# A change to a kernel

A Trainium2 kernel in raw Bass. Each change is traced through the code before it is run; then its result is given, and at the end why.

## The inputs

From the reference program:

~~~python
D_MODEL = 1024
BATCH = 1
SEQ = 256
DEPTH = 1
HEAD_DIM = 64
FOX_HEADS = 8
SWA_HEADS = 8
SWA_KV_HEADS = 2
SWA_GROUP = SWA_HEADS // SWA_KV_HEADS
WINDOW = 128
Q_BLOCK = 128
ROPE_THETA = 10000.0
N_GROUPS = 8
EXPERTS_PER_GROUP = 8
N_EXPERTS = N_GROUPS * EXPERTS_PER_GROUP
TOP_K = 2
D_EXPERT = D_MODEL // 2
MOE_BLOCK = 128
EPS = 1e-6
FOX_W = FOX_HEADS * HEAD_DIM
SWA_W = SWA_HEADS * HEAD_DIM
SWA_KV_W = SWA_KV_HEADS * HEAD_DIM
IN_SPLITS = (FOX_W, FOX_W, FOX_W, FOX_HEADS, SWA_W, SWA_KV_W, SWA_KV_W, D_MODEL, D_MODEL)
N_IN = sum(IN_SPLITS)
SPLIT_POINTS = tuple(int(v) for v in np.cumsum(IN_SPLITS)[:-1])
DEPTH_2 = 2
N_MIXERS = 2
N_MIX_HEADS = 12
W_MIX = N_MIX_HEADS * HEAD_DIM
N_MEM_HEADS = 4
W_MEM = N_MEM_HEADS * HEAD_DIM
N_MEM = 256
GMLP_CHUNK = 128
MOBA_BLOCK = 256
MOBA_TOPK = 3
MOBA_Q_BLOCK = 64
D_FF = int(math.ceil(8 * D_MODEL / 3 / 256) * 256)
ALPHA = (2.0 * DEPTH_2) ** 0.25
BETA = (8.0 * DEPTH_2) ** -0.25
LN_EPS = 1e-5
def setup_inputs(seed=0):
    out = dict(first_inputs(seed))
    for name, value in second_inputs(seed + 1).items():
        if name != "x":
            out[name + "_2"] = value
    return out
def setup_inputs(seed=0):
    import zlib
    import numpy as np
    out = dict(_drawn_inputs(seed))
    spreads = {}
    factors = {'b_gate': 4.441,
     'attn_sinks': 3.377,
     'b_group': 3.717,
     'b_expert': 4.104,
     'a_ln_v_g_2': 94.012,
     'a_ln_v_b_2': 94.418,
     'a_b_s_2': 9.187,
     'mem_2': 2.851,
     'w_mem_kv_2': 2.765}
    for name, (base, spread) in spreads.items():
        noise = np.random.default_rng([zlib.crc32(name.encode()), seed]).standard_normal(out[name].shape)
        drawn = base * np.exp(spread * noise) if base else spread * noise
        out[name] = __import__('jax').numpy.asarray(drawn.astype(out[name].dtype))
    for name, factor in factors.items():
        out[name] = (out[name] * factor).astype(out[name].dtype)
    return out
~~~

## The kernel

This version passes the check below. Parts that the changes do not touch are left out, as marked.

~~~python
import math
import numpy as np
import concourse.bass as bass
from concourse import mybir
F32 = mybir.dt.float32
F32R = mybir.dt.float32r
I32 = mybir.dt.int32
U32 = mybir.dt.uint32
ALU = mybir.AluOpType
ACT = mybir.ActivationFunctionType
X = mybir.AxisListType.X
P = 128
D = 1024
S = 256
KT = D // P
# ... lines 16 to 20 left out
EARLY = 44352
# ... lines 22 to 36 left out
class Signal:
# ... lines 38 to 40 left out
        self.at = {}
    def up(self, *points, by=1):
        self.n += by
        for point in points:
            self.at[point] = self.n
        return self.sem, by
    def of(self, point):
        return self.sem, self.at[point] if Signal.counted else self.at.get(point, 0)
    def now(self):
        return self.sem, self.n
    counted = False
class Blank:
    def then_inc(self, *a):
        return self
# ... lines 55 to 57 left out
class Lane:
# ... lines 59 to 61 left out
    def wait_ge(self, sem, value):
        if value > self.seen.get(sem.name, 0):
            self.seen[sem.name] = value
            if self.eng is not None:
                self.eng.wait_ge(sem, value)
# ... lines 67 to 100 left out
class Memory:
# ... lines 102 to 109 left out
        self.base = (self.nc.sbuf_base + 31) // 32 * 32
        self.sb("arena", ARENA)
        self.top = 0
    def region(self, name, n, at=None, dt=F32):
        if name not in self.views:
            if at is not None:
                self.top = at
            o = self.top
            self.top += n
            assert self.top <= ARENA, (name, self.top)
            self.views[name] = self.nc.alloc_sbuf_tensor_at(name, [P, n], dt, offset=self.base + 4 * o)[:, :]
        return self.views[name]
# ... lines 122 to 128 left out
class Bank:
    def __init__(self, t, was):
        self.t, self.was = t, was
class Psum:
# ... lines 133 to 136 left out
    def take(self, key, signal, point, hold=False):
        i = self.free.pop(0)
        was = self.emptied[i]
        self.emptied[i] = (signal, point)
        if not hold:
            self.free.append(i)
        self.where[key] = i
        return Bank(self.tensors[i], was[0].of(was[1]) if was else (signal.sem, 0))
# ... lines 145 to 150 left out
    def of(self, key):
        return self.tensors[self.where[key]]
# ... lines 153 to 158 left out
def cols(w, at, n=S):
# ... lines 160 to 164 left out
class Weights:
# ... lines 166 to 170 left out
        self.at = 0
# ... lines 172 to 193 left out
    def get(self, pe, view=None):
        i = self.at
        self.at += 1
        if i >= self.split:
            pe.wait_ge(*self.s_lo.of(i))
        view = view or self.chunks[i][0]
        return view(self.hi_[i % NB]), view(self.lo_[i % NB]), i
class Stream:
# ... lines 202 to 218 left out
    def lower_first(self, dve, half, signal):
        k = slice(half * (KT * S // 2), (half + 1) * (KT * S // 2))
# ... lines 221 to 230 left out
    def get(self, pe, lower=None):
        i = self.at
        self.at += 1
        pe.wait_ge(*(lower or self.s_lo).of(i))
        view = self.chunks[i][0]
        return view(self.hi[i % NH]), view(self.lo[i % NRAW]), i
# ... lines 237 to 245 left out
class Put:
    def __init__(self, first, dst, after=()):
        self.first, self.dst, self.after = first, dst, after
    def at(self, h0, nh, qt):
        return (slice(None), slice(self.first + h0 // 2, self.first + (h0 + nh) // 2), slice(qt * P, (qt + 1) * P))
def pair(t):
    return [w.rearrange("p (c s) -> p c s", s=S) for w in t]
def rows64(i):
    return slice(64 * i, 64 * i + 64)
def by_parity(n):
    return [list(range(0, n, 2)), list(range(1, n, 2))]
def memory_map(nc):
# ... lines 258 to 269 left out
    region = m.region
# ... lines 271 to 275 left out
    big_at = [EARLY, 0, m.free] + [i * SLOT for i in range(1, NS - 2)]
    assert EARLY + SLOT <= late
    m.big = [region(f"big{i}", SLOT, at) for i, at in enumerate(big_at)]
# ... lines 279 to 284 left out
    at = m.top
    m.oT = [region(f"oT{i}", KT * S, at - 2 * KT * S if i == 0 else None, F32R) for i in range(2)]
    at = m.top
# ... lines 288 to 295 left out
    at = m.top
# ... lines 297 to 301 left out
    m.vrow_a, m.vrow = region("vrow_a", P), region("vrow", P)
    assert m.top <= EARLY
    m.xn = region("xn", 2 * D, at)
    m.xn3 = m.xn.rearrange("p (t d) -> p t d", t=2)
    m.rot, m.ck = m.wsT[:, 0:2 * 640], m.kvmem[:, :]
    m.ckv = m.ck.rearrange("p (h s) -> p h s", h=8)
    m.xr = region("xr", 2 * D, free_m)
    m.memT = region("memT", KT * S)
    m.sel = [region(f"sel{i}", S) for i in range(2)]
    m.gsel = [region(f"gsel{i}", S) for i in range(2)]
    m.gselT = [region(f"gselT{i}", S) for i in range(2)]
    m.h2T = region("h2T", 2 * D)
    m.h2T4 = m.h2T.rearrange("p (t c s) -> p t c s", t=2, c=KT)
    m.xT_e = [region(f"xe{i}", KT * P, m.top - 2 * D if i == 0 else None) for i in range(2)]
    m.junk = region("junk", D)
    m.sil, m.gp, m.gT = region("sil", 512, m.top - D), region("gp", 512), region("gT", 512)
    m.yy = region("yy", 2 * D)
    m.ys = [m.yy[:, i * D:(i + 1) * D] for i in range(2)]
    m.lg = region("lg", 2 * 72)
    m.zb = region("zb", 2 * D)
    m.rr = region("rr", 1280)
    assert m.top <= EARLY
    m.z3 = m.zb.rearrange("p (t d) -> p t d", t=2)
    half = KT * S
    m.raw_b_at = [SLOT + i * half for i in range(NRAW - 1)] + [m.free]
    m.raw_b = [region(f"raw_b{i}", half, at) for i, at in enumerate(m.raw_b_at)]
    m.lo_b = [region(f"lo_b{i}", half, at, F32R) for i, at in enumerate(m.raw_b_at)]
# ... lines 329 to 334 stand in the diff
    m.osb_b = [region(f"o_b{i}", 512) for i in range(2)]
    m.qmT = region("qmT", 2 * S)
    assert m.top <= m.free
    side = free_m + 4 * D
    m.uT = region("uT", 6 * S, side)
    m.gb = [region(f"gb{i}", D) for i in range(2)]
    m.lvg, m.lvb = region("lvg", WM, side + 6 * S), region("lvb", WM, side + 6 * S + D)
    mix = side + 6 * S + 2 * D
    m.vg, m.vh = region("vg", 2 * WM, mix), region("vh", 2 * WM)
    m.g_fin = m.zb[:, 0:D]
# ... lines 345 to 350 stand in the diff
    return m
class Signals:
    def __init__(self, nc):
        self.nc, self.by_name, self.round_end = nc, {}, None
        self.ring_a = [Signal(nc, f"s_a_ring{i}") for i in range(NR)]
        self.ring_m = [Signal(nc, f"s_m_ring{i}") for i in range(NS + 1)]
        self.ring_b = [Signal(nc, f"s_b_ring{i}") for i in range(NRAW)]
    def __getitem__(self, name):
        if name not in self.by_name:
            self.by_name[name] = Signal(self.nc, f"s_{name}")
        return self.by_name[name]
    def in_round(self):
        return [s for n, s in self.by_name.items() if n[0:2] in ("m_", "r_")] + self.ring_m
    def restart(self):
        for s in [*self.by_name.values(), *self.ring_a, *self.ring_m, *self.ring_b]:
            s.n = 0
class Attention:
    def __init__(self, s, tag, buf, jobs, base, n_out, hold=0):
        self.jobs, self.base, self.hold = jobs, base, hold
        self.p, self.pt, self.o = buf
        self.units = [(job, hs) for job in jobs for hs in job.units]
        self.out_at = {}
        for job in jobs:
            for k in range(len(job.groups)):
                self.out_at[job.name, k] = n_out + len(self.out_at)
        self.end, self.n_out = base + len(self.units), n_out + len(self.out_at)
# ... lines 377 to 390 left out
def pe_attend(pe, ps, a, ident, fill):
    for step in [*a.steps(), len(a.units) + 4]:
        if step % 2 == 0 and step < len(a.units):
            two = a.units[step:step + 2]
            bs = [ps.take(("score", a.base + step + i), *((a.s_exps if job.mask is None else a.s_masked), a.base + step + i))
                  for i, (job, _) in enumerate(two)]
# ... lines 397 to 401 left out
            for i in range(len(two[0][1])):
                parts = [job.score(hs[i], job.qt, w) for _, hs in two]
                for k in range(len(parts[0])):
                    for b, part in zip(bs, parts):
                        pe.wait_ge(*b.was)
                        last = pe.matmul(b.t[:, i * w:(i + 1) * w], part[k][0], part[k][1],
                                         start=(k == 0), stop=(k == len(part) - 1))
            last.then_inc(*a.s_score.up(a.base + step))
        for go in fill.get(step, ()):
            go()
        if 0 <= step - 2 < len(a.units):
# ... lines 413 to 415 left out
            b = ps.take(("p", a.base + u), a.s_p_out, a.base + u)
            pe.wait_ge(*b.was)
# ... lines 418 to 421 left out
        for job, k in a.ripe(step):
            h0, nh = job.groups[k]
            n = a.out_at[job.name, k]
            b = ps.take(("o turned", n), a.s_o_lo, n)
            pe.wait_ge(*b.was)
# ... lines 427 to 430 left out
        if 0 <= step - 3 < len(a.units):
# ... lines 432 to 434 left out
            for i, h in enumerate(hs):
                k = h // PER_BANK
                n = a.out_at[job.name, k]
                if ("o", n) not in job.opened:
                    job.opened[("o", n)] = ps.take(("o", n), a.s_o_out, n, hold=True)
                    pe.wait_ge(*job.opened[("o", n)].was)
# ... lines 441 to 449 left out
def act_attend(act, ps, a, fill):
    for step in [*a.steps(), len(a.units) + 4]:
        if step % 2 == 0 and step < len(a.units):
            for u in range(step, min(step + 2, len(a.units))):
# ... lines 454 to 462 left out
                for i, h in enumerate(hs):
# ... lines 464 to 469 left out
        for go in fill.get(step, ()):
            go()
        for job, k in a.ripe(step):
            h0, nh = job.groups[k]
            n = a.out_at[job.name, k]
            h3, _ = pair(job.put.dst)
# ... lines 476 to 478 left out
def dve_attend(dve, ps, a, fill):
    for step in [*a.steps(), len(a.units) + 4]:
        if step % 2 == 0 and step < len(a.units):
            for u in range(step, min(step + 2, len(a.units))):
# ... lines 483 to 486 left out
                pick = slice(hs[0], hs[-1] + 1, hs[1] - hs[0])
                nm = job.nm[:, pick]
                dve.wait_ge(*a.s_score.of(a.base + u // 2 * 2))
                if job.mask is None:
                    dve.tensor_reduce(nm, s3, X, ALU.max, negate=True).then_inc(*a.s_masked.up(("max", a.base + u)))
                    dve.wait_ge(*a.s_masked.now())
                    dve.tensor_scalar(nm, nm, SCALE, None, ALU.mult).then_inc(*a.s_peak.up(a.base + u))
                else:
                    if u >= 4:
                        dve.wait_ge(*a.s_p_turned.of(a.base + u - 4))
                    dve.scalar_tensor_tensor(p3, s3, SCALE, job.mask.unsqueeze(1).broadcast_to([P, nh, w]), ALU.mult,
                                             ALU.add).then_inc(*a.s_masked.up(a.base + u))
                    dve.wait_ge(*a.s_masked.now())
                    if job.sinks is None:
                        dve.tensor_reduce(nm, p3, X, ALU.max, negate=True).then_inc(*a.s_peak.up(a.base + u))
                    else:
                        dve.tensor_reduce(nm, p3, X, ALU.max, negate=True).then_inc(*a.s_masked.up(("max", a.base + u)))
# ... lines 504 to 506 left out
                        if a.last(u):
                            dve.wait_ge(*a.s_peak.now())
                            dve.tensor_tensor(job.rc, job.sinks[:, 0:job.heads], job.nm, ALU.add).then_inc(
                                *a.s_sink.up(a.base + u))
        for go in fill.get(step, ()):
# ... lines 512 to 520 left out
        for job, k in a.ripe(step):
            h0, nh = job.groups[k]
            n = a.out_at[job.name, k]
            h3, l3 = pair(job.put.dst)
# ... lines 525 to 530 left out
        if 0 <= step - 3 < len(a.units) and a.last(step - 3):
# ... lines 532 to 535 left out
            if job.sinks is not None:
                dve.tensor_tensor(job.sm, job.sm, rc, ALU.add).then_inc(*a.s_masked.up(("sum", a.base + u)))
# ... lines 538 to 541 left out
            for k, (h0, nh) in enumerate(job.groups):
# ... lines 543 to 549 left out
class Program:
# ... lines 551 to 559 left out
        self.ps = Psum(m.banks)
# ... lines 561 to 593 left out
    def sp_first(self):
# ... lines 595 to 610 left out
        for dst, src in ((m.wr3[:, :, 0:8], T["w_group"][0].rearrange("(p c) n -> p c n", c=KT)),
# ... lines 612 to 615 left out
            sp.dma_start(dst, src).then_inc(*s["router"].up("all", by=16))
# ... lines 617 to 675 left out
        for w, n, base in ((m.iota32, 32, -FAR), (m.iota64, 64, 0)):
# ... lines 677 to 695 left out
    def across(self, w, src, name, evicted, ready):
        pe = self.pe
        wh, wl, i = w.get(pe)
        sh, sl = pair(src)
        b = self.ps.take(name, evicted, name)
        pe.wait_ge(*b.was)
        for c in range(KT):
            pe.wait_ge(*ready[0].of((ready[1], c // 2)))
            for j in range(2):
                n = slice(j * P, (j + 1) * P)
                last = pe.mm3(b.t[:, j * S:(j + 1) * S], wh[:, c, n], wl[:, c, n], sh[:, c, :], sl[:, c, :],
                              c + j == 0, c + j == KT)
        last.then_inc(*w.s_used.up(i, name))
    def down(self, w, src, name, evicted, ready):
        pe = self.pe
        wh, wl, i = w.get(pe)
        sh, sl = pair(src)
        b = self.ps.take(name, evicted, name)
        pe.wait_ge(*b.was)
        for c in range(KT):
            pe.wait_ge(*ready[0].of((ready[1], c // 2)))
            for t in range(2):
                at = slice(t * P, (t + 1) * P)
                last = pe.mm3(b.t[:, t * S:(t + 1) * S], sh[:, c, at], sl[:, c, at], wh[:, c, :], wl[:, c, :],
                              c + t == 0, c + t == KT)
        last.then_inc(*w.s_used.up(i, name))
    def onto(self, w, banks, src, name, emptied, ready, c0, begin, end, tag=None, between=None):
        pe = self.pe
        wh, wl, i = w.get(pe)
# ... lines 725 to 727 left out
        for c, t, h in order:
            if len(banks) < 4:
                banks.append(self.ps.take((name, len(banks)), emptied, (name, len(banks)), hold=True))
                pe.wait_ge(*banks[-1].was)
            for signal, point in ready(c):
                pe.wait_ge(*signal.of(point))
            n, half = slice(t * P, (t + 1) * P), slice(h * 512, (h + 1) * 512)
            last = pe.mm3(banks[2 * t + h].t[:, :], sh[:, c0 + c, n], sl[:, c0 + c, n], wh[:, c, half], wl[:, c, half],
# ... lines 736 to 743 left out
    def pe_first(self):
        pe, ps, m, s, w = self.pe, self.ps, self.m, self.s, self.w_a
        b = ps.take("an", s["vec"], "attn")
# ... lines 747 to 749 left out
        bs = [ps.take(("xn", c), s["hT"], ("w", c // 2)) for c in range(0, KT, 2)]
        for t in range(2):
            pe.wait_ge(*s["xn"].of(t))
            for c in range(0, KT, 2):
                b3 = bs[c // 2].t[:, :].rearrange("p (c s) -> p c s", c=2)
# ... lines 755 to 760 left out
        for n in ("q0", "q1"):
            self.across(w, m.hT, n, s["evicted"], hT)
        b = ps.take("vec", s["vec"], "all")
        pe.wait_ge(*b.was)
        pe.wait_ge(*s["vrow"].of("all"))
        pe.transpose(b.t[:, 0:88], m.vrow[0:88, :], m.ident[0:88, 0:88]).then_inc(*s["vec_turned"].up("all"))
        for n in ("k0", "k1"):
            self.across(w, m.hT, n, s["evicted"], hT)
        for n in ("v0", "v1"):
            self.down(w, m.hT, n, s["evicted"], hT)
        wh, wl, i = w.get(pe)
        sh, sl = pair(m.hT)
        for t in range(2):
            b = ps.take(("pf", t), s["evicted"], ("pf", t))
            pe.wait_ge(*b.was)
            for c in range(KT):
                at = slice(t * P, (t + 1) * P)
                last = pe.mm3(b.t[:, 0:264], sh[:, c, at], sl[:, c, at], wh[:, c, :], wl[:, c, :], c == 0, c == KT - 1)
# ... lines 779 to 781 left out
        def gate(i):
            return lambda: self.across(w, m.hT, ("gate", i), s["evicted"], hT)
        gate(0)()
        b = ps.take("forget", s["forget"], "all")
        pe.wait_ge(*b.was)
# ... lines 787 to 796 left out
        def turn_rotated():
            for t in range(2):
                b = ps.take(("rot", t), s["rot_out"], t)
                pe.wait_ge(*b.was)
# ... lines 801 to 804 left out
            b = ps.take(("rot", "k"), s["rot_out"], "k")
            pe.wait_ge(*b.was)
# ... lines 807 to 810 left out
        def onward(k, i):
            wh, wl, chunk = w.get(pe, by_four)
            pe.wait_ge(*s["o_lo"].of(("swa1" if k else "fox1", 0)))
            for j in range(0, 4, 2):
                b = ps.take(("on", k, i, j), s["gated"], ("read", k, i, j))
                pe.wait_ge(*b.was)
                for h in range(2):
                    n = slice((j + h) * P, (j + h + 1) * P)
                    for c in range(4):
                        last = pe.mm3(b.t[:, h * S:(h + 1) * S], wh[:, c, n], wl[:, c, n], oh3[:, 4 * k + c, :],
# ... lines 821 to 829 left out
        def turn_x(t):
            pe.wait_ge(*s["x_attended"].of(("x1", 2 * t + 1)))
            xk = m.x3[:, t, :].rearrange("p (n k) -> p k n", k=8)
            for h in range(2):
                b = ps.take(("h2", t, h), self.copied(t, h), (t, h))
                pe.wait_ge(*b.was)
# ... lines 836 to 838 left out
        def logits(t, h):
            if h == 0:
                b = ps.take(("logits", t), s["route"], ("lg", t))
                pe.wait_ge(*b.was)
# ... lines 843 to 858 left out
        bs = [ps.take(("mem", c), s["memT"], c) for c in range(0, KT, 2)]
        for t in range(2):
            pe.wait_ge(*s["mem"].of("all"))
            for c in range(0, KT, 2):
                pe.wait_ge(*bs[c // 2].was)
                b3 = bs[c // 2].t[:, :].rearrange("p (c s) -> p c s", c=2)
# ... lines 865 to 871 left out
        b = ps.take("count", s["route"], "pos")
        pe.wait_ge(*b.was)
# ... lines 874 to 878 left out
        b = ps.take("most", s["rounds"], "max")
        pe.wait_ge(*b.was)
# ... lines 881 to 887 left out
    def pe_gather(self, q, k0, s_gathered, s_xe):
        pe, ps, m = self.pe, self.ps, self.m
        xr4 = m.xr.rearrange("p (t k n) -> p t k n", t=2, k=8)
        s3 = m.sel[q % 2].rearrange("p (t n) -> p t n", t=2)
        b = ps.take(("xe", q, k0), s_xe, (q, k0))
        pe.wait_ge(*b.was)
# ... lines 894 to 898 left out
    def pe_turn_g(self, q):
        pe, ps, m, s = self.pe, self.ps, self.m, self.s
        g3 = m.gsel[q % 2].rearrange("p (t n) -> p t n", t=2)
        b = ps.take(("gselT", q), s["m_gselT"], q)
        pe.wait_ge(*b.was)
# ... lines 904 to 910 left out
    def act_first(self):
        act, ps, m, s, w = self.act, self.ps, self.m, self.s, self.w_a
# ... lines 913 to 927 left out
        def evict(name, dst, src):
            act.wait_ge(*s["used"].of(name))
            act.copy(dst, src).then_inc(*s["evicted"].up(name))
        at = [0]
# ... lines 932 to 984 left out
        def sigmoids():
            act.wait_ge(*s["evicted"].now())
            for i in range(2):
                at_ = slice(i * 8 * S, (i + 1) * 8 * S)
# ... lines 989 to 992 left out
        for i in range(2):
            split()
            for j in (0, 2):
                at_ = slice((4 * i + j) * S, (4 * i + j + 2) * S)
# ... lines 997 to 1029 left out
    def dve_split(self, dst, gain, off, tmp, turned, s_hi, s_w, name, midway=None):
# ... lines 1031 to 1037 left out
        for c in range(0, KT, 2):
# ... lines 1039 to 1041 left out
            for i in range(2):
                of = 0.0 if off is None else m.vec[:, off + c + i:off + c + i + 1]
                last = dve.tensor_scalar(w[:, i * S:(i + 1) * S], src[:, i * S:(i + 1) * S],
                                         m.vec[:, gain + c + i:gain + c + i + 1], of, ALU.mult, ALU.add)
# ... lines 1046 to 1048 left out
            h, l = (z[:, c * S:(c + 2) * S] for z in dst)
# ... lines 1050 to 1053 left out
    def dve_first(self):
        dve, ps, m, s, w = self.dve, self.ps, self.m, self.s, self.w_a
# ... lines 1056 to 1068 left out
        at = [0]
# ... lines 1070 to 1081 left out
        dve.tensor_tensor(z.rearrange("p (t h) -> p t h", t=2), self.pj3[:, :, 0:8],
                          self.bfb.unsqueeze(1).broadcast_to([P, 2, 8]), ALU.add).then_inc(*s["lf"].up("z"))
# ... lines 1084 to 1086 left out
        dve.tensor_scalar(az, az, 1.0, None, ALU.add).then_inc(*s["lf"].up("plus"))
# ... lines 1088 to 1100 left out
        dve.tensor_scalar(rn, ang, 1.0 / (2 * math.pi), rnd_, ALU.mult, ALU.add).then_inc(*rope.up("turns"))
        dve.wait_ge(*rope.now())
        dve.tensor_scalar(rn, rn, -rnd_, None, ALU.add).then_inc(*rope.up("whole"))
        c1v, c2v = 6.28125, 0.001934051513671875
        for cv in (c1v, c2v, 2 * math.pi - c1v - c2v):
            dve.wait_ge(*rope.now())
            dve.scalar_tensor_tensor(ang, rn, -cv, ang, ALU.mult, ALU.add).then_inc(*rope.up(("rest", cv)))
# ... lines 1108 to 1111 left out
        dve.tensor_scalar(ang, ang, math.pi / 2, None, ALU.add).then_inc(*rope.up("quarter"))
# ... lines 1113 to 1115 left out
        dve.tensor_tensor(ang, ang, rn, ALU.add).then_inc(*rope.up("under"))
# ... lines 1117 to 1130 left out
        for t in range(2):
# ... lines 1132 to 1141 left out
            for at_, i, j, op in ((0, 0, 1, ALU.subtract), (32, 2, 3, ALU.add)):
# ... lines 1143 to 1150 left out
        def fox_part(i):
            split()
            dve.wait_ge(*s["sigmoid"].of(1))
            for j in (0, 2):
                at_ = slice((4 * i + j) * S, (4 * i + j + 2) * S)
# ... lines 1156 to 1164 left out
        for i in range(2):
            split()
            for j in (0, 2):
                at_ = slice((4 * i + j) * S, (4 * i + j + 2) * S)
# ... lines 1169 to 1174 left out
                dve.tensor_tensor(gs, gs, m.gates[:, at_], ALU.add).then_inc(*s["gated"].up(("sum", i, j)))
# ... lines 1176 to 1183 left out
        def add(t, h):
            xs = m.x3[:, t, h * 512:(h + 1) * 512]
            dve.wait_ge(*s["used"].of(("x1", 2 * t + h)))
            dve.tensor_tensor(xs, ps.of(("x1", 2 * t + h))[:, :], xs, ALU.add).then_inc(
                *s["x_attended"].up(("x1", 2 * t + h)))
        lg3 = m.lg.rearrange("p (t n) -> p t n", t=2)
        def biased(t):
            dve.wait_ge(*s["logits"].of(t))
            dve.scalar_tensor_tensor(lg3[:, t, :], ps.of(("logits", t))[:, 0:72], r[t], m.brt, ALU.mult,
                                     ALU.add).then_inc(*s["route"].up(("lg", t)))
        add(0, 0)
        add(0, 1)
        add(1, 0)
        self.dve_mean("h", 0)
        self.copy_x(dve.tensor_copy, 0, 1)
        add(1, 1)
# ... lines 1200 to 1206 left out
    def dve_mean(self, tag, t):
        dve, m, s = self.dve, self.m, self.s
        dve.wait_ge(*s["rms_act"].of(("sum", tag, t)))
        dve.tensor_scalar(m.tiny(f"r1_{tag}{t}"), m.tiny(f"ss_{tag}{t}"), 1.0 / D, EPS, ALU.mult, ALU.add).then_inc(
# ... lines 1211 to 1268 left out
    def load_m(self, sp, i):
# ... lines 1270 to 1273 left out
        else:
            for j in range(2):
                n = slice(j * SLOT // 2, (j + 1) * SLOT // 2)
# ... lines 1277 to 1293 left out
    def dve_route(self):
        dve, ps, m, s, v = self.dve, self.ps, self.m, self.s, self.route
# ... lines 1296 to 1320 left out
        dve.tensor_reduce(v["es"], v["tmp"].rearrange("p (a g) -> p a g", g=8), X, ALU.add).then_inc(*route.up("es"))
# ... lines 1322 to 1332 left out
        dve.scalar_tensor_tensor(v["eid3"], v["gif"].unsqueeze(2).broadcast_to([P, 2, 2]), 8.0, v["tif3"], ALU.mult,
                                 ALU.add).then_inc(*route.up("eid"))
# ... lines 1335 to 1340 left out
        dve.tensor_tensor(v["A3"], pick4[:, :, 0, :], pick4[:, :, 1, :], ALU.add).then_inc(*route.up("A"))
# ... lines 1342 to 1346 left out
        dve.scalar_tensor_tensor(v["pos"], ps.of("count")[:, 0:128], -float(FAR), v["Am"], ALU.add, ALU.mult).then_inc(
# ... lines 1348 to 1354 left out
        dve.tensor_reduce(mxc, ps.of("most")[:, 0:64], X, ALU.max).then_inc(*done.up("max"))
# ... lines 1356 to 1358 left out
        dve.tensor_reduce(rfl, cap8, X, ALU.add).then_inc(*done.up("sum"))
# ... lines 1360 to 1362 left out
        dve.tensor_reduce(v["se"], v["eg"], X, ALU.add).then_inc(*route.up("se"))
        own()
        dve.wait_ge(*s["route_act"].of("e2"))
        dve.scalar_tensor_tensor(v["gt3"][:, :, 0], v["e2"], 1.0, v["se"], ALU.add, ALU.mult).then_inc(*route.up("sum"))
# ... lines 1367 to 1374 left out
        dve.tensor_tensor(v["G3"], ga4[:, :, 0, :], ga4[:, :, 1, :], ALU.add).then_inc(*route.up("G"))
# ... lines 1376 to 1380 left out
        at = 4 * (q % NQ)
# ... lines 1382 to 1389 left out
        at = 4 * (q % NQ)
# ... lines 1391 to 1397 left out
        dve, ps, m = self.dve, self.ps, self.m
# ... lines 1399 to 1412 left out
    def pe_round(self):
        pe, ps, m, s = self.pe, self.ps, self.m, self.s
# ... lines 1415 to 1417 left out
        def combine(q):
# ... lines 1419 to 1421 left out
            for t in range(2):
                for h in range(2):
                    b = ps.take(("combine", q, t, h), s["m_x"], (q, t, h))
                    pe.wait_ge(*b.was)
                    pe.matmul(b.t[:, :], m.gselT[n][:, t * P:(t + 1) * P], m.ys[n][:, h * 512:(h + 1) * 512],
                              start=True, stop=True).then_inc(*s["m_combine"].up((q, t, h)))
        def memory(layer):
# ... lines 1429 to 1431 left out
            b = ps.take(("km", layer), s["m_kv_out"], ("k", layer))
            pe.wait_ge(*b.was)
# ... lines 1434 to 1438 left out
            b = ps.take(("vm", layer), s["m_kv_out"], ("v", layer))
            pe.wait_ge(*b.was)
# ... lines 1441 to 1460 left out
        for q in range(NQ):
            n = q % 2
            xe = m.xT_e[n].rearrange("p (k n) -> p k n", k=8)
            h1 = ps.take(("h1", q), s["m_silu"], q, hold=True)
            h3 = ps.take(("h3", q), s["m_gated"], q, hold=True)
            pe.wait_ge(*h1.was)
            pe.wait_ge(*h3.was)
# ... lines 1468 to 1488 left out
            b = ps.take(("hT", q), s["m_hT"], q)
            pe.wait_ge(*b.was)
# ... lines 1491 to 1496 left out
            if q == 3:
                wsr, chunk = self.get_m()
                for i in range(0, 12, 3):
                    b = ps.take(("ws", i), s["m_ws"], i)
                    pe.wait_ge(*b.was)
# ... lines 1502 to 1504 left out
            two = [ps.take(("y", q, h), s["m_y" if q + 1 < NQ else "c_y"], (q, h)) for h in range(2)]
            for b in two:
                pe.wait_ge(*b.was)
            pe.wait_ge(*s["m_hT"].of(q))
            if q + 1 < NQ:
                each, chunk = self.get_four()
                for h, b in enumerate(two):
# ... lines 1512 to 1518 left out
            for r in range(4):
                w, i = self.get_m()
                for h, b in enumerate(two):
# ... lines 1522 to 1528 left out
    def act_round(self):
        act, ps, m, s = self.act, self.ps, self.m, self.s
        act.wait_ge(*s["rounds"].of("all"))
        for q in range(NQ):
# ... lines 1533 to 1536 left out
            act.activation(m.sil, ps.of(("h1", q))[:, :], ACT.Silu).then_inc(*s["m_silu"].up(q))
# ... lines 1538 to 1555 left out
        act, ps, m, s = self.act, self.ps, self.m, self.s
# ... lines 1557 to 1561 left out
    def dve_round(self):
        dve, ps, m, s = self.dve, self.ps, self.m, self.s
        dve.wait_ge(*s["rounds"].of("all"))
        def combine(q):
            for t in range(2):
                for h in range(2):
# ... lines 1568 to 1571 left out
                    dve.tensor_tensor(xs, ps.of(("combine", q, t, h))[:, :], xs, ALU.add).then_inc(
# ... lines 1573 to 1600 left out
    def between_rounds(self):
        nc, pe, act, dve, ps, m, s, v = self.nc, self.pe, self.act, self.dve, self.ps, self.m, self.s, self.route
# ... lines 1603 to 1608 left out
        for i, (t, h) in enumerate(((0, 0), (0, 1), (1, 0), (1, 1))):
            pe.matmul(ps.tensors[others[i]][:, :], m.gselT[q % 2][:, t * P:(t + 1) * P],
                      m.ys[q % 2][:, h * 512:(h + 1) * 512], start=True, stop=True).then_inc(*s["r_combine"].up((t, h)))
        for i, (t, h) in enumerate(((0, 0), (0, 1), (1, 0), (1, 1))):
# ... lines 1613 to 1615 left out
            dve.tensor_tensor(xs, ps.tensors[others[i]][:, :], xs, ALU.add).then_inc(*s["r_x"].up((t, h)))
# ... lines 1617 to 1626 left out
        self.ps = Psum(m.banks)
        dve.tensor_scalar(v["pos"], v["pos"], -float(CAP), None, ALU.add).then_inc(*s["r_pos"].up("next"))
# ... lines 1629 to 1636 left out
    def last_plan(self):
# ... lines 1638 to 1641 left out
        for layer, (wi, order) in enumerate(((T["a_w_in_2"][0], (3, 4, 5, 6, 0, 1, 2)),
# ... lines 1643 to 1651 left out
        self.w_b = Stream(m, chunks, s.ring_b, s["hi_b"], s["lo_b"], s["used_b"])
# ... lines 1653 to 1677 left out
    def sp_last(self):
# ... lines 1679 to 1687 left out
        for dst, src in ((m.lvg, T["a_ln_v_g_2"][0]), (m.lvb, T["a_ln_v_b_2"][0])):
            sp.dma_start(dst, src.partition_broadcast(P)).then_inc(*s["lv"].up("all", by=16))
        sp.wait_ge(*s["m_sel"].of(("gsel", NQ - 1)))
        for k in range(2):
            sp.dma_start(m.bsb[64 * k:64 * k + 64, :].rearrange("p (c t) -> p c t", c=6),
                         T["a_b_s_2"][0].rearrange("(c k) t -> k c t", k=2)[k].partition_broadcast(64)).then_inc(
                             *s["bs"].up("all", by=16))
# ... lines 1695 to 1708 left out
        for j, (t, h) in enumerate(((0, 0), (0, 1), (1, 0), (1, 1))):
            n = slice(h * 512, (h + 1) * 512)
# ... lines 1711 to 1714 left out
    def pe_last(self):
        pe, ps, m, s, w = self.pe, self.ps, self.m, self.s, self.w_b
        def turn(n, t):
            for h in range(2):
                b = ps.take(("z", n, t, h), s["xT"], (n, t, h))
                pe.wait_ge(*s["x_b"].of((n, t, h)))
                pe.wait_ge(*b.was)
# ... lines 1722 to 1725 left out
        xh, xl = pair(m.xT)
        def rows_tile(b, wh, wl, n, t, midway=None):
            at = slice(t * P, (t + 1) * P)
            for c in range(KT):
                if midway and c == KT // 2:
                    midway()
                pe.wait_ge(*s["xT"].of((n, t, c // 4)))
                last = pe.mm3(b[:, t * S:(t + 1) * S], xh[:, c, at], xl[:, c, at], wh[:, c, :], wl[:, c, :],
                              c == 0, c == KT - 1)
            return last
        def lead(n, three):
            got = []
            for k, (name, evicted) in enumerate(three):
                wh, wl, i = w.get(pe, s["lo_first"] if n + k == 0 else None)
                b = ps.take(name, evicted, name, hold=True)
                pe.wait_ge(*b.was)
                rows_tile(b.t, wh, wl, n, 0, (lambda: turn(n, 1)) if k == 2 else
                          (lambda: pe.wait_ge(*w.s_lo.of(0))) if n + k == 0 else None)
                got.append((name, b.t, wh, wl, i))
            for name, b, wh, wl, i in got:
                rows_tile(b, wh, wl, n, 1).then_inc(*s["used_b"].up(i, name))
                ps.let(name)
        def by_rows_(name, evicted, n):
            wh, wl, i = w.get(pe)
            b = ps.take(name, evicted, name)
            pe.wait_ge(*b.was)
            rows_tile(b.t, wh, wl, n, 0)
            rows_tile(b.t, wh, wl, n, 1).then_inc(*s["used_b"].up(i, name))
        def across(name, evicted, n):
            wh, wl, i = w.get(pe)
            b = ps.take(name, evicted, name)
            pe.wait_ge(*b.was)
            pe.wait_ge(*s["xT"].of((n, 1, 1)))
            for c in range(KT):
                for j in range(2):
# ... lines 1761 to 1766 stand in the diff
            order = [(c, h) for h in range(2) for c in range(2)] if end else [(c, h) for c in range(2) for h in range(2)]
            at = slice(t * P, (t + 1) * P)
            for c, h in order:
                k = 2 * t + h
                if k not in banks:
                    b = ps.take((name, k), s["z"], (name, k), hold=True)
                    pe.wait_ge(*b.was)
                    banks[k] = b.t[:, :]
                for signal, point in ready(c0 + c, t):
                    pe.wait_ge(*signal.of(point))
                half = slice(h * 512, (h + 1) * 512)
                last = pe.mm3(banks[k], sh[:, c0 + c, at], sl[:, c0 + c, at], wh[:, c, half], wl[:, c, half],
                              begin and c == 0, end and c == 1)
                if end and c == 1:
                    ps.let((name, k))
                    if h == 0:
                        last.then_inc(*s["used_b"].up((name, k)))
            return last
        def onto(banks, src, name, c0, begin, ready):
            wh, wl, i = w.get(pe)
            onto_tile((wh, wl), banks, src, name, c0, 0, begin, False, ready)
            onto_tile((wh, wl), banks, src, name, c0, 1, begin, False, ready).then_inc(*s["used_b"].up(i))
        def tail(n, banks, name, parts):
            got = []
            def first():
                src, c0, ready = parts[len(got)]
                wh, wl, i = w.get(pe)
                end = len(got) == len(parts) - 1
                last = onto_tile((wh, wl), banks, src, name, c0, 0, False, end, ready)
                if end:
                    last.then_inc(*s["used_b"].up((name, 1)))
                got.append(((wh, wl), i))
            def rest():
                while len(got) < len(parts):
                    first()
                for k, (src, c0, ready) in enumerate(parts):
                    wl_, i = got[k]
                    end = k == len(parts) - 1
                    onto_tile(wl_, banks, src, name, c0, 1, False, end, ready).then_inc(
                        *s["used_b"].up(i, *([(name, 3)] if end else [])))
                    if k == 1 and n < 4:
                        turn(n, 0)
            return first, rest
        def turn_f(layer, i):
            b = ps.take(("ft", layer, i), s["f_lo"], (layer, i))
            pe.wait_ge(*b.was)
            pe.wait_ge(*s["f"].of(("u", layer, i)))
            for j in range(2):
                for t in range(2):
                    last = pe.transpose(b.t[:, j * S + t * P:j * S + (t + 1) * P],
                                        m.sg[i][:, t * S + j * P:t * S + (j + 1) * P], m.ident[:, :])
            last.then_inc(*s["f_turned"].up((layer, i)))
        def ffn(layer):
            n, name, banks = 2 * layer + 1, ("ffn", layer), {}
            lead(n, [(("g", layer, 0), s["silu"]), (("u", layer, 0), s["f"]), (("g", layer, 1), s["silu"])])
            by_rows_(("u", layer, 1), s["f"], n)
            def part(i):
# ... lines 1824 to 1833 stand in the diff
            tail(n + 1, banks, name, [part(i) for i in range(self.n_f - 3, self.n_f)])[1]()
        q = NQ - 1
        for t in range(2):
            for h in range(2):
                b = ps.take(("c", t, h), s["c_x"], (t, h))
                pe.wait_ge(*b.was)
                pe.wait_ge(*s["c_y"].of((q, h)))
                pe.wait_ge(*s["m_gselT"].of(q))
                pe.matmul(b.t[:, :], m.gselT[q % 2][:, t * P:(t + 1) * P], m.ys[q % 2][:, h * 512:(h + 1) * 512],
                          start=True, stop=True).then_inc(*s["c_out"].up((t, h)))
        turn(0, 0)
        ev = s["evicted_b"]
        lead(0, [(("v", 0, i), s["gelu"]) for i in range(3)])
        across(("qm", 0), ev, 0)
        across(("uT", 0), ev, 0)
        def spatial():
            for i in range(0, 12, 4):
                b = ps.take(("sp", i), s["mixed"], ("read", i), hold=True)
                pe.wait_ge(*b.was)
                b4 = b.t[:, :].rearrange("p (c t s) -> p c t s", c=2, t=2)
                for t in range(2):
                    pe.wait_ge(*s["vh"].of(t))
                    for c in range(2):
                        for k in range(2):
                            h = i + 2 * c + k
                            last = pe.matmul(b4[64 * k:64 * k + 64, c, t, :], self.vh3[:, t, h * 64:h * 64 + 64],
                                             m.wsT[:, h * P:(h + 1) * P], start=True, stop=True)
                last.then_inc(*s["spatial"].up(i))
        fill = {0: [lambda: across(("uT", 1), ev, 0)], 2: [lambda: across(("uT", 2), ev, 0)], 3: [spatial]}
# ... lines 1863 to 1870 left out
        across(("qm", 1), ev, 2)
        banks1 = {}
        def outs(c, t):
            return [(s["o_lo_b"], (f"moba{c // 2}{t}" if c < 6 else f"mem1{t}", 0))]
        fill = {4 * i + 2 * k: [lambda i=i, name=name: across((name, 1, i), ev, 2)]
                for i in range(3) for k, name in enumerate("qk")}
        first, rest = tail(3, banks1, ("mix", 1), [(cat, c0, outs) for c0 in (0, 2, 4)])
        fill.update({13: [lambda: onto(banks1, cat, ("mix", 1), 6, True, outs)], 16: [first], 19: [first]})
        pe_attend(pe, ps, self.moba, m.ident, fill)
        rest()
        ffn(1)
    def act_last(self):
        act, ps, m, s, w = self.act, self.ps, self.m, self.s, self.w_b
        at = [0]
        def split(n=NH):
            w.upper(act, at[0] + n)
            at[0] += 1
        def split_x(n, t, halves=(0, 1)):
            for h in halves:
                act.wait_ge(*s["z_turned"].of((n, t, h)))
                act.copy(pair(m.xT)[0][:, 4 * h:4 * h + 4, t * P:(t + 1) * P],
                         ps.of(("z", n, t, h))[:, :].rearrange("p (c s) -> p c s", c=4)).then_inc(
                             *s["xT_hi"].up((n, t, h)))
        def evict(name, dst, tiles=False):
            src = ps.of(name)[:, :]
# ... lines 1896 to 1904 stand in the diff
                act.wait_ge(*s["f_turned"].of((layer, i)))
                act.copy(m.fT[i][0], ps.of(("ft", layer, i))[:, :]).then_inc(*s["f_hi"].up((layer, i)))
                return
            act.wait_ge(*s["f"].of(("u", layer, i)))
            act.copy(m.fT[i % 3][0], m.sg[i % 2]).then_inc(*s["f_hi"].up((layer, i)))
        def ffn(layer):
            for i in range(2):
                split()
                silu(layer, i)
                split()
            upper_f(layer, 0)
            for i in range(2, self.n_f):
                split()
                if i == 2:
                    upper_f(layer, 1)
                silu(layer, i)
                split()
                upper_f(layer, i)
                if i < self.n_f - 1:
                    split()
            self.act_warm(ACT.Sqrt)
        def root(n, t):
            r1 = m.tiny(f"r1_{n}{t}")
            act.wait_ge(*s["stat"].of((n, t, "var")))
            act.activation(r1, r1, ACT.Sqrt).then_inc(*s["root"].up((n, t)))
# ... lines 1930 to 1965 left out
        for i in range(3):
            split()
            act.wait_ge(*s["used_b"].of(("v", 0, i)))
# ... lines 1969 to 1977 left out
        def gelu_u():
            for i in range(3):
                at_ = slice(2 * i * S, (2 * i + 2) * S)
# ... lines 1981 to 1984 left out
        for i in range(0, 12, 4):
            at_ = slice((i // 2) * S, (i // 2 + 2) * S)
# ... lines 1987 to 1993 left out
        def heads(name, i):
            dst = {"q": m.qb, "k": m.kb}
            split()
            evict((name, 1, i), dst[name][:, 2 * i * S:(2 * i + 2) * S])
# ... lines 1998 to 2002 left out
        fill = {4 * i + 2 * k: [lambda i=i, name=name: heads(name, i)] for i in range(3) for k, name in enumerate("qk")}
# ... lines 2004 to 2009 left out
    def dve_last(self):
        dve, ps, m, s, w = self.dve, self.ps, self.m, self.s, self.w_b
        at = [0]
# ... lines 2013 to 2015 left out
        def lower_x(n, t, halves=(0, 1)):
            for h in halves:
                blocks = slice(4 * h, 4 * h + 4), slice(t * P, (t + 1) * P)
                xh, xl = pair(m.xT)
                dve.wait_ge(*s["xT_hi"].of((n, t, h)))
                dve.tensor_tensor(xl[:, blocks[0], blocks[1]],
                                  ps.of(("z", n, t, h))[:, :].rearrange("p (c s) -> p c s", c=4),
                                  xh[:, blocks[0], blocks[1]].bitcast(F32), ALU.subtract).then_inc(
                                      *s["xT"].up((n, t, h)))
        def normed(n, t, name):
            stat = s["stat"]
            st, ag, r1, r2 = (m.tiny(f"{k}_{n}{t}", c) for k, c in (("st", 12), ("ag", 2), ("r1", 1), ("r2", 1)))
            for h in range(2):
                zs, xs = m.z3[:, t, h * 512:(h + 1) * 512], m.x3[:, t, h * 512:(h + 1) * 512]
                dve.wait_ge(*s["used_b"].of((name, 2 * t + h)))
                dve.wait_ge(*s["x_b"].of((n - 1, t, h)))
                dve.scalar_tensor_tensor(zs, xs, ALPHA, ps.of((name, 2 * t + h))[:, :], ALU.mult, ALU.add).then_inc(
                    *s["z"].up((name, 2 * t + h)))
                dve.wait_ge(*s["z"].now())
                dve.bn_stats(st[:, 6 * h:6 * h + 6], zs).then_inc(*stat.up((n, t, h)))
            dve.wait_ge(*stat.now())
            dve.bn_aggr(ag, st).then_inc(*stat.up((n, t, "mean")))
            dve.wait_ge(*stat.now())
            dve.tensor_scalar(r1, ag[:, 1:2], LN_EPS, None, ALU.add).then_inc(*stat.up((n, t, "var")))
            dve.wait_ge(*s["root"].of((n, t)))
            dve.reciprocal(r2, r1).then_inc(*stat.up((n, t, "scale")))
            dve.wait_ge(*stat.now())
            dve.wait_ge(*s["gain"].of(n))
            dve.wait_ge(*s["bias"].of(n))
            for h in range(2):
                k = slice(h * 512, (h + 1) * 512)
                dve.scalar_tensor_tensor(m.z3[:, t, k], m.z3[:, t, k], ag[:, 0:1], m.gb[0][:, k], ALU.subtract,
                                         ALU.mult).then_inc(*stat.up((n, t, h, "gain")))
# ... lines 2049 to 2054 stand in the diff
            dve.tensor_tensor(m.sg[i % 2], m.sg[i % 2], ps.of(("u", layer, i))[:, :], ALU.mult).then_inc(
                *s["f"].up(("u", layer, i)))
        def lower_f(layer, i):
            src = ps.of(("ft", layer, i))[:, :] if i < 2 else m.sg[i % 2]
            dve.wait_ge(*s["f_hi"].of((layer, i)))
            dve.tensor_tensor(m.fT[i % 3][1], src, m.fT[i % 3][0].bitcast(F32), ALU.subtract).then_inc(
                *s["f_lo"].up((layer, i)))
        def ffn(layer):
            for i in range(2):
                split()
                split()
                times(layer, i)
            lower_f(layer, 0)
            for i in range(2, self.n_f):
# ... lines 2069 to 2076 stand in the diff
        def norm(n, name):
            if n != 3:
                split()
            normed(n, 0, name)
            split()
            lower_x(n, 0)
            normed(n, 1, name)
            lower_x(n, 1)
            split()
        own = s["rms_last"]
        def sum_up(t, h):
            xs = m.x3[:, t, h * 512:(h + 1) * 512]
            dve.wait_ge(*s["c_out"].of((t, h)))
            dve.wait_ge(*s["m_x"].of((NQ - 2, t, h)))
            dve.tensor_tensor(xs, ps.of(("c", t, h))[:, :], xs, ALU.add).then_inc(*s["c_x"].up((t, h)))
        def mean_x(t):
            ss = m.tiny(f"ss_z{t}", 2)
            dve.wait_ge(*s["c_ss"].of((t, 1)))
            dve.scalar_tensor_tensor(m.tiny(f"r1_z{t}"), ss[:, 0:1], EPS * D, ss[:, 1:2], ALU.add, ALU.add).then_inc(
                *own.up(("sum", t)))
        def scale_x(t):
            r1, r2 = m.tiny(f"r1_z{t}"), m.tiny(f"r2_z{t}")
            dve.wait_ge(*s["root"].of((0, t)))
            dve.reciprocal(r2, r1).then_inc(*own.up(("scale", t)))
            dve.wait_ge(*own.now())
            dve.wait_ge(*s["g_fin"].of("in"))
# ... lines 2103 to 2121 left out
        def normed_v(t):
# ... lines 2123 to 2130 left out
            dve.tensor_scalar(r1, ag[:, 1:2], LN_EPS, None, ALU.add).then_inc(*own.up(("var", t)))
# ... lines 2132 to 2138 left out
            dve.scalar_tensor_tensor(self.vh3[:, t, :], self.vh3[:, t, :], r2, m.lvb, ALU.mult, ALU.add).then_inc(
# ... lines 2140 to 2148 left out
        dve.wait_ge(*s["bs"].of("all"))
        dve.wait_ge(*s["vh"].now())
        for i in range(0, 12, 4):
            b4 = ps.of(("sp", i))[:, :].rearrange("p (c t s) -> p c t s", c=2, t=2)
            at_ = slice((i // 2) * S, (i // 2 + 2) * S)
# ... lines 2154 to 2156 left out
            for c in range(2):
                last = dve.tensor_tensor(v[:, c * S:(c + 1) * S].rearrange("p (t s) -> p t s", t=2), b4[:, c],
                                         bias[:, c:c + 1, :].broadcast_to([P, 2, P]), ALU.add)
# ... lines 2160 to 2249 left out
~~~

## The check

Each version is built for the chip and then run in the instruction-level simulator with its race detector on. The run must end, and the outputs must be finite and agree with the reference within bounds. A version can fail by a data race, a semaphore race, a deadlock, NaN or inf, wrong values, a read of memory that it has not written, or a refusal by the build. The simulator fills memory that was never written with NaN and refuses most reads of bytes that still belong to an earlier tile.

## Change 1, to the kernel above

~~~diff
--- before.py
+++ after.py
@@ -329,6 +329,7 @@
     hi_at = [free_m + 2 * D, free_m, m.free + half, 0, half]
     m.hi_b = [region(f"hi_b{i}", half, at, F32R) for i, at in enumerate(hi_at)]
     m.xT = [region(f"xT{i}", half, EARLY if i == 0 else None, F32R) for i in range(2)]
+    m.xT_both = m.nc.alloc_sbuf_tensor_at("xT_both", [P, 2 * half], F32R, offset=m.base + 4 * EARLY)[:, :]
     m.catT = [region(f"cat{i}", half, 4 * SLOT if i == 0 else None, F32R) for i in range(2)]
     m.pb_b = [region(f"p_b{i}", 512) for i in range(4)]
     m.ptb_b = [region(f"pt_b{i}", 512) for i in range(2)]
@@ -345,6 +346,7 @@
     m.bsb = region("bsb", 6 * P, side + 7312 + 2 * D)
     assert m.top <= EARLY
     m.sg = [region(f"sg{i}", 2 * S, side if i == 0 else None) for i in range(2)]
+    m.fs = region("fs", 2 * S)
     m.fT = [[region(f"f{i}{j}", 2 * S, mix if i + j == 0 else None, F32R) for j in range(2)] for i in range(3)]
     m.qb = region("qb", 6 * S, side)
     m.kb, m.vb = region("kb", 6 * S, mix), region("vb", 2 * WM)
@@ -1761,6 +1763,19 @@
                     k, at = slice(j * P, (j + 1) * P), slice(j * S, (j + 1) * S)
                     last = pe.mm3(b.t[:, at], wh[:, c, k], wl[:, c, k], xh[:, c, :], xl[:, c, :], c + j == 0, c + j == KT)
             last.then_inc(*s["used_b"].up(i, name))
+        x_both = m.xT_both.rearrange("p (z c s) -> p c z s", z=2, c=KT)
+        def across_wide(name, part, n):
+            wh, wl, i = w.get(pe)
+            bs = [ps.take((*name, j), s["part"], (*part, j)) for j in range(2)]
+            pe.wait_ge(*s["xT"].of((n, 1, 1)))
+            for j, b in enumerate(bs):
+                k = slice(j * P, (j + 1) * P)
+                pe.wait_ge(*b.was)
+                for c in range(KT):
+                    pe.matmul(b.t[:, :].rearrange("p (z s) -> p z s", z=2), wh[:, c, k], x_both[:, c], start=(c == 0),
+                              stop=False)
+                    last = pe.matmul(b.t[:, S:2 * S], wl[:, c, k], xh[:, c, :], start=False, stop=(c == KT - 1))
+                last.then_inc(*(s["used_b"].up(i, (*name, j)) if j else s["used_b"].up((*name, j))))
         def onto_tile(wl_, banks, src, name, c0, t, begin, end, ready):
             wh, wl = wl_
             sh, sl = src
@@ -1824,10 +1839,10 @@
                 return pair(m.fT[i % 3]), 0, lambda c, t: [(s["f_lo"], (layer, i))]
             turn_f(layer, 0)
             for i in range(2, self.n_f):
-                across(("g", layer, i), s["silu"], n)
+                across_wide(("g", layer, i), ("g", layer, i), n)
                 if i == 2:
                     turn_f(layer, 1)
-                across(("u", layer, i), s["f"], n)
+                across_wide(("u", layer, i), ("u", layer, i), n)
                 if i < self.n_f - 1:
                     src, _, ready = part(i - 2)
                     onto(banks, src, name, 0, i == 2, ready)
@@ -1896,9 +1911,11 @@
             act.wait_ge(*s["used_b"].of(name))
             act.copy(dst, src.rearrange("p (t n) -> p t n", t=2) if tiles else src).then_inc(*s["evicted_b"].up(name))
         def silu(layer, i):
+            if i >= 2:
+                act.wait_ge(*s["part"].of(("g", layer, i, 1)))
+                act.activation(m.sg[i % 2], m.sg[i % 2], ACT.Silu).then_inc(*s["silu"].up(("g", layer, i)))
+                return
             act.wait_ge(*s["used_b"].of(("g", layer, i)))
-            if i >= 2:
-                act.wait_ge(*s["f_lo"].of((layer, i - 2)))
             act.activation(m.sg[i % 2], ps.of(("g", layer, i))[:, :], ACT.Silu).then_inc(*s["silu"].up(("g", layer, i)))
         def upper_f(layer, i):
             if i < 2:
@@ -2049,6 +2066,18 @@
                 dve.wait_ge(*stat.now())
                 dve.scalar_tensor_tensor(m.x3[:, t, k], m.z3[:, t, k], r2, m.gb[1][:, k], ALU.mult,
                                          ALU.add).then_inc(*s["x_b"].up((n, t, h)))
+        def part(name, layer, i, dst):
+            for j in range(2):
+                b = ps.of((name, layer, i, j))
+                at = slice(j * S, (j + 1) * S)
+                dve.wait_ge(*s["used_b"].of((name, layer, i, j)))
+                dve.tensor_reduce(dst[:, at], b[:, :].rearrange("p (z s) -> p s z", z=2), X, ALU.add).then_inc(
+                    *s["part"].up((name, layer, i, j)))
+        def times_wide(layer, i):
+            part("u", layer, i, m.fs)
+            dve.wait_ge(*s["part"].now())
+            dve.wait_ge(*s["silu"].of(("g", layer, i)))
+            dve.tensor_tensor(m.sg[i % 2], m.sg[i % 2], m.fs, ALU.mult).then_inc(*s["f"].up(("u", layer, i)))
         def times(layer, i):
             dve.wait_ge(*s["used_b"].of(("u", layer, i)))
             dve.wait_ge(*s["silu"].of(("g", layer, i)))
@@ -2069,8 +2098,10 @@
                 split()
                 if i == 2:
                     lower_f(layer, 1)
+                dve.wait_ge(*s["f_lo"].of((layer, i - 2)))
+                part("g", layer, i, m.sg[i % 2])
                 split()
-                times(layer, i)
+                times_wide(layer, i)
                 lower_f(layer, i)
                 if i < self.n_f - 1:
                     split()
~~~

### Trace

1. The hunks, in order.
- Memory map: adds `m.xT_both`, an F32R tensor [128, 4096] at word `EARLY`, over both `xT` regions (`half` = 8·256 = 2048).
- Memory map: adds `m.fs`, 512 words, straight after `sg1`.
- `pe_last`: adds `x_both` and `across_wide`: two PSUM banks per chunk, keys `(*name, j)`, emptied by `s["part"]`, increments on `s["used_b"]`.
- PE `ffn`: chunks i ≥ 2 use `across_wide` for g and u.
- ACT `silu`: for i ≥ 2 runs in place on `sg[i % 2]` after `s["part"]`; drops the waits on `used_b` and on `f_lo (layer, i - 2)`.
- DVE: adds `part` and `times_wide`.
- DVE `ffn`: adds a wait on `f_lo (layer, i - 2)`, `part("g", ...)` into `sg[i % 2]`, and `times_wide`.

2. Is `xT_both` written before it is read? The writers are `act.copy(pair(m.xT)[0][...])` in `split_x` and the `dve.tensor_tensor(xl[...])` in `lower_x`, under the names `xT0` and `xT1`. `xT0` covers words 44352 to 46399 and `xT1` 46400 to 48447; `xT_both` covers 44352 to 48447. In `"p (z c s) -> p c z s"`, z steps 2048 words and c steps 256, so `x_both[:, c]` is `xh[:, c]` followed by `xl[:, c]`. The bytes are the right ones. No line writes under the name `xT_both`. The kernel already overlays `raw_b` (F32) and `lo_b` (F32R) at one address, and `lo_b` depends on bytes in that range, but the lines that write them are left out. Whether the simulator counts these bytes as belonging to another tensor is not decided by any printed line. This stays an open risk.

3. Ordering of the x read. `pe.wait_ge(*s["xT"].of((n, 1, 1)))` precedes the matmuls, and `lower_x` raises that point last, each half after its `xT_hi` wait. The next write of `xT` follows `turn(n + 1, ·)`, a later PE instruction. The Trainium skill (TensorE) states that matmuls complete in program order, and a transpose is a matmul. Closed.

4. Operands and accumulation. The first matmul writes [128, 2, 256] fp32 = 512 columns, one bank, with a moving operand of 512 elements, at the limit. The z step of 2048 elements fits the 16-bit step field. At c = 0, `start=True` clears the bank and writes all 512 columns; the second matmul (`start=False`) adds into columns 256 to 511, whose bits are now set. At c = 3 and c = 7 both add. Columns 0 to 255 hold wh·xh and columns 256 to 511 hold wh·xl + wl·xh: the three products that the arguments of `mm3` suggest (its body is left out). `stop=True` falls only on the half-bank matmul; the Trainium skill (PSUM) gives the last-matmul flag no observable effect. `tensor_reduce` over `"p (z s) -> p s z"` adds the halves into 256 columns, with one PSUM input and an SBUF output, legal on VectorE. The layout equals that of `across`: block j at columns j·256.

5. Where does `fs` lie? With WM taken as `W_MIX` = 768, `mix` = side + 1536 + 2048 = side + 3584. `sg` covers side to side + 1023 and `fs` side + 1024 to side + 1535, the tail of `uT` and `qb`. `gb0` starts at side + 1536 and `fT` is placed at `mix`, so nothing moves and nothing live is hit. Earlier users are the mixing stage, which feeds the mix matmuls that `normed` waits for. The later writer is `evict` into `qb` on ACT, after the layer-0 norm: `root` waits on `stat`, raised by DVE after `normed` waits on `used_b`, which follows `f_lo` of the last chunk, itself behind `f`. Ordered.

6. Reuse of `fs` on DVE. `times_wide(i)` reads `fs` and raises `f`; `lower_f(i)` waits `f_hi (layer, i)`, which ACT raises after `act.wait_ge(*s["f"].of(("u", layer, i)))`. The next write of `fs` in trip i + 1 comes after that wait. The read follows `dve.wait_ge(*s["part"].now())`. Both directions hold.

7. Reuse of `sg`. Trip i = 2 writes `sg0`: its reader was `turn_f(layer, 0)`, and `f_lo (layer, 0)` follows `f_hi`, which follows `f_turned`. Trip i = 3 writes `sg1` after `f_lo (layer, 1)`, same chain. Trip i = 6 writes `sg0` after `f_lo (layer, 4)`, which covers ACT's copy and DVE's own subtract. With D_FF = 2816 and chunks of 256 the last trip is i = 10, `sg0` after `f_lo (layer, 8)`. The removed ACT wait has moved to the new writer. ACT waits `part (g, i, 1)`; both reduces raise one counter from one engine, so that value needs both. The multiply waits on `silu`.

8. What guards `fT[i % 3]`? `upper_f(i)` overwrites it while `onto` for part i − 3, issued in PE trip i − 1, must be done. ACT waits on `f (u, i)`, raised after DVE waits `used_b (u, i, 1)`, a PE matmul later than that `onto`. For i = 5: `onto` of part 2 in trip 4, covered. `lower_f` follows `f_hi`.

9. Counts of `used_b`. Each wide chunk now increments twice: j = 0 at point `(*name, 0)`, j = 1 at points `i` and `(*name, 1)`. The weight slot is released by point `i` after the last read of `wh`, `wl`. All increments come from PE. The removed points `("g", layer, i)` and `("u", layer, i)` for i ≥ 2 have no printed waiter left.

10. Banks. Before trip 2 the takes are g0, u0, g1, u1, ft0, with all eight banks in rotation. Trip 2 takes g20, g21, ft1, u20, u21, then `onto` holds four banks. From trip 3 four banks rotate and each trip takes four. After u21 the queue front holds g1, u1, ft0, g20, which `onto` takes, waiting on `silu (g, 1)`, `f (u, 1)`, `f_lo (0)` and `part (g, 2, 0)`. The rest is g21, ft1, u20, u21, so g30 waits `part (g, 2, 1)`, g31 `f_lo (1)`, u30 and u31 `part (u, 2, ·)`. From trip 4 each bank waits on a `part` point of the trip before. The two banks of one call are distinct, and DVE reads bank j only after its `used_b` point, so PE and DVE never share a bank.

11. Can a cycle form? DVE in trip i runs split, `part g`, split, `times_wide`, `lower_f`, split. The new blocking point is `part g` before the second `split()`. It needs PE's g chunk i, whose weights need an earlier lower split. In the old order ACT's `silu` blocked on the same g chunk between its two splits, and DVE's split lags ACT's upper, so PE could not need the second split for g. ACT's `silu(i)` now waits on DVE's `part`, which lies behind DVE's first split of trip i. That split needs an ACT upper; if the two counters run level it is ACT's first split of the trip, issued before `silu`. The DVE `split` and `Stream.upper` are left out. In trip 2, `lower_f(layer, 1)` stands before `part g`: it needs `f_hi (1)`, issued on ACT before `silu(2)`, which needs `turn_f(1)`, issued on PE after g chunk 2. The takes g20, g21 and ft1 wait only on points of the preceding norm or earlier. No cycle appears in the printed lines.

12. Weighing. No printed line gives a race, a wrong sum or a cycle. The riskiest new access is DVE's write of `sg[i % 2]`, closed by `dve.wait_ge(*s["f_lo"].of((layer, i - 2)))`. Open are the read through the alias `xT_both`, the builder's view of an F32R operand produced under another name, and the split counters. None is certain from the code. The forecast is a pass.

Verdict before the run: it passes the check (chance of passing: 62 in 100).

### Result

The version read memory that it had not written, or went out of bounds.

~~~text
RuntimeError: Attempt to read data for sbuf tensor xT_both_137 (id: 111) accessed memory that's potentially conflicting with
  - xT0_135 (line 120, 
~~~

## Trying a fix

Step 2 left this risk open. `xT_both_137` is the tensor `across_wide` reads through `x_both`; `split_x` and `lower_x` write its bytes as `xT0_135` and its neighbour. The message is cut after "line 120,". A repair must give writers and readers one owner, here at the allocation.

~~~diff
--- before.py
+++ after.py
@@ -329,6 +329,6 @@
     hi_at = [free_m + 2 * D, free_m, m.free + half, 0, half]
     m.hi_b = [region(f"hi_b{i}", half, at, F32R) for i, at in enumerate(hi_at)]
-    m.xT = [region(f"xT{i}", half, EARLY if i == 0 else None, F32R) for i in range(2)]
-    m.xT_both = m.nc.alloc_sbuf_tensor_at("xT_both", [P, 2 * half], F32R, offset=m.base + 4 * EARLY)[:, :]
+    m.xT_both = region("xT_both", 2 * half, EARLY, F32R)
+    m.xT = [m.xT_both[:, i * half:(i + 1) * half] for i in range(2)]
     m.catT = [region(f"cat{i}", half, 4 * SLOT if i == 0 else None, F32R) for i in range(2)]
     m.pb_b = [region(f"p_b{i}", 512) for i in range(4)]
~~~

Writers through `m.xT` and the wide reader now name one tensor, at the old addresses and with the old total of 4096 words, so the ownership refusal should go. Slices of a region are already rearranged and bitcast elsewhere. The `xT` wait still orders both halves before the read. The remaining risk is a fault hidden behind the first: the mixed-width accumulation, the left-out split counters or the doubled `used_b` counts. The traced orders favour a pass. Chance of passing: 84 in 100.

The patched version passed the check.

The run confirms that one allocation ends the refusal, and the doubled `used_b` counts and mixed-width accumulation drew no objection; the patched version was not run on a chip. Addresses, instructions and waits are unchanged, so the patch only quiets the check on the same program. It gives up no overlap and no part of the change, just the separate names `xT0` and `xT1`.

## Why change 1 failed

The rule is the check's own: the simulator refuses most reads of bytes that still belong to another tensor, and the message shows that it goes by allocated tensor, not by address. Before the change `xh` and `xl` read the `xT` regions under the writers' names.

By the code only the checker objects: the bytes are the intended ones, and the read follows `pe.wait_ge(*s["xT"].of((n, 1, 1)))` (not run on a chip).

The trace in hindsight. Step 2 reached the deciding fact, "No line writes under the name `xT_both`", then dropped it: "Whether the simulator counts these bytes as belonging to another tensor is not decided by any printed line." The description of the check states that most reads of bytes still belonging to an earlier tile are refused. `xT_both` had its own `alloc_sbuf_tensor_at` call, unlike views such as `m.xn3` or `m.ys`.

The step cited the overlay of `raw_b` and `lo_b`, and itself noted that the lines that write them are left out; so the name under which `lo_b` is written is unknown, and the overlay was no evidence of tolerance.

Step 12 carried this on with "None is certain from the code", although the read occurs on every schedule, ahead of the `sg` write that it ranked riskiest. The addresses of steps 2 and 5 hold. Step 10's list of the takes before trip 2 is incomplete: `lead` also calls `turn(n, 1)`, which takes two banks. Those are the banks that g21 and ft1 take next, so the order from trip 2 on stays as step 10 gives it. The trace named no second definite fault, and the patched version showed none in the check.

To carry over. When a change allocates a new SBUF tensor over the bytes of existing ones to read them as one wide operand, check that before each read those bytes were last written through that same tensor; matching addresses and correct waits do not satisfy the simulator. Slices of one allocation share an owner, while separate allocations at one address do not.
